# A change to a kernel

A Trainium2 kernel in raw Bass. Each change is traced through the code before it is run; then its result is given, and at the end why.

## The inputs

From the reference program:

~~~python
D_MODEL = 1024
BATCH = 1
SEQ = 1024
DEPTH = 2
DEC_BATCH = 8
DEC_SEQ = 16
PAST_LEN = 128
CHUNK = 64
N_MIXERS = 2
N_A = (DEPTH + 1) // 2
N_B = DEPTH // 2
H_A = 4
DK = D_MODEL // (2 * H_A)
DV = D_MODEL // H_A
QK_W = H_A * DK
V_W = H_A * DV
A_PROJ = 2 * QK_W + 2 * V_W + 2 * H_A
GATE_CAP = 15.0
F_BIAS = 3.0
MLP_CHUNK = 128
G_B = 4
MLP_INNER = 2 * D_MODEL
DG = MLP_INNER // G_B
D_FF = -(-8 * D_MODEL // (3 * 256)) * 256
EPS = 1e-6
kernel_name = 'hybrid_mlstm_chunkmlp_stream_step'
_drawn_inputs = setup_inputs
def setup_inputs(seed: int = 0) -> dict:
    key = jax.random.key(seed)
    ks = jax.random.split(key, 24)
    f32 = jnp.float32
    nrm = lambda k, s, sc: jax.random.normal(k, s, f32) * sc
    a_b_gate = jnp.concatenate([
        nrm(ks[8], (N_A, H_A), 0.1),
        F_BIAS + nrm(ks[9], (N_A, H_A), 0.5)], axis=-1)
    return {
        'x_prompt': nrm(ks[0], (BATCH, SEQ, D_MODEL), 1.0),
        'x_sample': nrm(ks[1], (DEC_BATCH, DEC_SEQ, D_MODEL), 1.0),
        'state_C': nrm(ks[2], (DEC_BATCH, N_A, H_A, DV, DK), 0.1),
        'state_n': nrm(ks[3], (DEC_BATCH, N_A, H_A, DK), 0.5),
        'state_m': nrm(ks[4], (DEC_BATCH, N_A, H_A), 0.5),
        'g_mix': 1.0 + nrm(ks[5], (DEPTH, D_MODEL), 0.02),
        'g_ffn': 1.0 + nrm(ks[6], (DEPTH, D_MODEL), 0.02),
        'g_final': 1.0 + nrm(ks[7], (D_MODEL,), 0.02),
        'a_w_in': nrm(ks[10], (N_A, D_MODEL, A_PROJ), D_MODEL ** -0.5),
        'a_b_gate': a_b_gate,
        'a_g_out': 1.0 + nrm(ks[11], (N_A, V_W), 0.02),
        'a_w_out': nrm(ks[12], (N_A, V_W, D_MODEL), V_W ** -0.5),
        'b_w_in': nrm(ks[13], (N_B, D_MODEL, 2 * MLP_INNER), D_MODEL ** -0.5),
        'b_g_v': 1.0 + nrm(ks[14], (N_B, MLP_INNER), 0.02),
        'b_w_s': nrm(ks[15], (N_B, G_B, MLP_CHUNK, MLP_CHUNK), MLP_CHUNK ** -0.5),
        'b_b_s': 1.0 + nrm(ks[16], (N_B, G_B, MLP_CHUNK), 0.02),
        'b_w_out': nrm(ks[17], (N_B, MLP_INNER, D_MODEL), MLP_INNER ** -0.5),
        'f_w_gu': nrm(ks[18], (DEPTH, D_MODEL, 2 * D_FF), D_MODEL ** -0.5),
        'f_w_down': nrm(ks[19], (DEPTH, D_FF, D_MODEL), D_FF ** -0.5),
    }
def setup_inputs(seed=0):
    import zlib
    import numpy as np
    out = dict(_drawn_inputs(seed))
    spreads = {}
    factors = {'g_ffn': 2.974, 'g_final': 2.865, 'a_g_out': 4.658, 'b_g_v': 2.786, 'b_b_s': 5.418}
    for name, (base, spread) in spreads.items():
        noise = np.random.default_rng([zlib.crc32(name.encode()), seed]).standard_normal(out[name].shape)
        drawn = base * np.exp(spread * noise) if base else spread * noise
        out[name] = __import__('jax').numpy.asarray(drawn.astype(out[name].dtype))
    for name, factor in factors.items():
        out[name] = (out[name] * factor).astype(out[name].dtype)
    return out
~~~

## The kernel

This version passes the check below. Parts that the changes do not touch are left out, as marked.

~~~python
from contextlib import ExitStack
import concourse.bass as bass
import concourse.mybir as mybir
from concourse.alu_op_type import AluOpType as ALU
ACT = mybir.ActivationFunctionType
F32 = mybir.dt.float32
F32R = mybir.dt.float32r
P = 128
D = 1024
KD = D // P
SEQ = 1024
DEC_B, DEC_S = 8, 16
NT = (SEQ + DEC_B * DEC_S) // P
NP = SEQ // P
TOK = NT * P
NG = 3
TG = TOK // NG
TPG = NT // NG
H, DK, DV = 4, 128, 256
QK_W, V_W = H * DK, H * DV
A_PROJ = 2 * QK_W + 2 * V_W + 2 * H
CAP = 15.0
# ... lines 23 to 25 left out
FPG = NF // G_B
# ... lines 27 to 33 stand in the diff
class WeightPhase:
    def __init__(self, before, iterations, slots, back):
        self.base = before.end if before else 0
        self.n, self.slots = len(slots), slots
        self.end = self.base + iterations * self.n
        self.back = back
    def count(self, i, u, add=0):
        return i * self.n + (self.base + u + add)
    def raw(self, u):
        return (self.base + u) % 2
# ... lines 44 to 51 stand in the diff
W_BO = WeightPhase(W_BU, KD // 2, [1, 2, 0, 2], [3, 2, 3, 2])
V_ROUNDS = [range(0, 5), range(5, NT)]
V_BANK = [0, 1, 2, 3, 4, 5, 6, 7, 4]
VW = 2 * P
KH = KD // 2
# ... lines 57 to 121 left out
def build(nc, x_prompt, x_sample, state_C, state_n, state_m, g_mix, g_ffn, g_final,
# ... lines 123 to 126 left out
    with ctx:
        def sb(name, shape, dt=F32, stack=ctx):
            return stack.enter_context(nc.sbuf_tensor(name, shape, dt))
        def sem(name):
            return ctx.enter_context(nc.semaphore(name))
        xT = sb("xT", [P, KD, TOK])
        w_raw = [sb(f"w_raw{r}", [P, KD, P]) for r in range(2)]
        w_hi = [sb(f"w_hi{s}", [P, KD, P], F32R) for s in range(3)]
        w_lo = [sb(f"w_lo{s}", [P, KD, P], F32R) for s in range(3)]
        ident = sb("ident", [P, P])
        ones = sb("ones", [P, P])
        gains = sb("gains", [P, G_ALL])
        r_tok = gains[:, 0:NT]
        tri = sb("tri", [P, P])
        tri_s = sb("tri_s", [P, P])
        eps_t = sb("eps_t", [P, 1])
        with ExitStack() as part:
            xn_hi = sb("xn_hi", [P, KD, TOK], F32R, part)
            xn_lo = sb("xn_lo", [P, KD, TOK], F32R, part)
# ... lines 146 to 166 left out
        sq_late = xs_rows[1][:, n_row - KD * TOK:n_row].rearrange("p (g k t) -> p g k t", g=NG, k=KD)
        def sq_first(where, s):
            at = (s * N_X + X_T2) * n_block
            return xs_rows[where][:, at:at + KD * TG].rearrange("p (k t) -> p k t", k=KD)
        sq_ffn = [[sq_first(0, 0), sq_first(1, 0), sq_first(0, 1)][g] for g in range(NG)]
# ... lines 172 to 180 stand in the diff
        with ExitStack() as part:
            def pa(name, shape, dt=F32):
                return sb(name, shape, dt, part)
            hold_r = pa("hold_r", [P, TOK])
            qT = pa("qT", [P, TOK])
            v_tok = pa("v_tok", [P, NT, DV + 1])
            sig_o = pa("sig_o", [P, 2, TOK])
            dmat = pa("dmat", [P, NT, P])
            qw = pa("qw", [P, TOK])
            with ExitStack() as sub:
                kT = sb("kT", [P, TOK], F32, sub)
                k_tok = sb("k_tok", [P, NT, DK], F32, sub)
# ... lines 193 to 207 left out
            b_first = pa("b_first", [P, DEC_B])
            b_mem = pa("b_mem", [P, DEC_B])
# ... lines 210 to 215 stand in the diff
        num_flat = num[:, :, :].rearrange("p c v -> p (c v)")
# ... lines 217 to 223 stand in the diff
        reset = h_tail[0:H * NT, 3 * P:4 * P]
# ... lines 225 to 246 left out
                rstd_b = sb("rstd_b", [P, TOK], F32, sub)
# ... lines 248 to 255 left out
        ps = [ctx.enter_context(nc.psum_tensor(f"ps{b}", [P, 512], F32)) for b in range(8)]
        def bank(b, n=TG):
            return ps[b % 8][:, 0:n]
        const_ok = sem("const_ok")
        x_loaded = [sem(f"x_loaded{g}") for g in range(NG)]
        rows_loaded = sem("rows_loaded")
        small_loaded = sem("small_loaded")
        xt_pe, xt_dve, xt_act = sem("xt_pe"), sem("xt_dve"), sem("xt_act")
        gains_turned, gains_ready = sem("gains_turned"), sem("gains_ready")
        gt_rms, a_oscaled = sem("gt_rms"), sem("a_oscaled")
        raw_loaded = [sem("raw_loaded0"), sem("raw_loaded1")]
        raw_clear = sem("raw_clear")
        hi_split, split, used = sem("hi_split"), sem("units_split"), sem("units_used")
# ... lines 269 to 276 left out
        squared, summed = sem("squared"), sem("summed")
        r_sum, r_root, r_ready = sem("r_sum"), sem("r_root"), sem("r_ready")
        y_sum, y_root, y_done = sem("y_sum"), sem("y_root"), sem("y_done")
        b_rstd_kept, b_rstd_back = sem("b_rstd_kept"), sem("b_rstd_back")
        n_full, n_hi, n_lo = sem("n_full"), sem("n_hi"), sem("n_lo")
        dve_step = sem("dve_step")
        act_step = sem("act_step")
# ... lines 284 to 290 stand in the diff
        rows_kept, m_back, wi_back, den_sq = sem("rows_kept"), sem("m_back"), sem("wi_back"), sem("den_sq")
        a_ssq, a_fac, a_hlo, a_sqrt = sem("a_ssq"), sem("a_fac"), sem("a_hlo"), sem("a_sqrt")
        wd_mm, wd_add = sem("wd_mm"), sem("wd_add")
# ... lines 294 to 302 left out
        d_add = [sem(f"d_add{x}") for x in range(2)]
# ... lines 304 to 318 left out
        def tok(t, g):
            return t[..., g * TG:(g + 1) * TG]
        def tiles(ap):
            return ap.rearrange("p (c t) -> p c t", c=TPG)
        def wide(t):
            return t[:, :, :].rearrange("p (k a) n -> p k (a n)", a=2)
# ... lines 325 to 338 left out
        def _(sp):
# ... lines 340 to 370 left out
            def head(h):
                def load_vo(u):
                    at = 2 * QK_W + (u % 2) * P + (V_W if u >= 4 else 0)
# ... lines 374 to 381 stand in the diff
                        sp.dma_start(row_kept[2 * k:2 * k + 2].rearrange("h q (c p) -> (h q c) p", p=P),
# ... lines 383 to 385 left out
                    sp.wait_ge(gate_dve, 6)
# ... lines 387 to 450 left out
            for u in range(2 * V_GROUPS):
                sp.wait_ge(split, W_BV.count(0, u, -1))
# ... lines 453 to 459 stand in the diff
# ... lines 460 to 621 left out
        def _(pe):
# ... lines 623 to 636 left out
            def unit_piece(phase, u, g, b, norm=None, frees=None):
                def ready(k):
                    pe.wait_ge(n_lo, lo_done(norm, g, k))
                return passes(bank(b), phase.slots[u], range(KD), lambda k: tok(xn_hi[:, k, :], g),
# ... lines 641 to 654 stand in the diff
            pe.wait_ge(const_ok, 1)
            for c in range(NT):
# ... lines 657 to 664 left out
                for half in range(2):
                    t = 2 * c + half
                    if t >= 8:
                        pe.wait_ge(xt_act if half else xt_dve, (t - 8) // 2 + 1)
                    for k in range(4):
# ... lines 670 to 680 stand in the diff
# ... lines 681 to 693 left out
            def gates_max():
# ... lines 695 to 700 stand in the diff
            def gates_last():
                pe.wait_ge(gate_dve, 4)
                for c0, c1, m in ((0, NP, last), (NP, NT, blk_last)):
                    ins = pe.matmul(by_head(6, 2 * P)[:, :, c0:c1], m[:, :], cm[:, :, c0:c1], start=True, stop=True)
                ins.then_inc(gate_pe, 1)
            def gates_decay():
                pe.wait_ge(gate_dve, 5)
                pe.matmul(ps[6][:, 0:H * DEC_B], ones[:, :], dmat[:, 0, 0:H * DEC_B], start=True, stop=True)
                pe.matmul(ps[6][0:DEC_B, P:P + H], b_first[:, :], pack[:, :, Q_DECAY, NP], start=True, stop=True)\
                    .then_inc(gate_pe, 1)
                rows = pack[:, :, :, :].rearrange("p h q c -> p (h q c)")
                n = 2 * NQ * NT
# ... lines 713 to 784 stand in the diff
                    for c in range(g * TPG, (g + 1) * TPG):
                        ins = pe.matmul(bank(t)[:, (c % TPG) * P:(c % TPG + 1) * P], kT[:, c * P:(c + 1) * P],
# ... lines 787 to 874 left out
            def ffn(layer, n, bank_free):
# ... lines 876 to 885 left out
                def first_piece(kind, c, q):
                    b = first_bank(c, q)
                    for h in range(2):
                        pos = 4 * kind + 2 * c + h
                        def ready(k):
                            if kind == 0 and c == 0:
                                pe.wait_ge(x_los, 40 * layer + KD * q + KH * h + k + 1)
                        pe.wait_ge(left_lo, prepared(layer, 0, pos))
# ... lines 894 to 900 stand in the diff
                        if g == 0:
                            pe.wait_ge(hl, step(i, 8, 7 if first else 5))
# ... lines 903 to 922 left out
                for at, (c, q) in enumerate(FIRST_GATE):
# ... lines 924 to 929 left out
# ... lines 930 to 936 stand in the diff
# ... lines 937 to 959 left out
            def v_half(group, tiles_, h):
                u = 2 * group + h
                pe.wait_ge(split, W_BV.count(0, u, 1))
                for c in tiles_:
                    if h == 0:
                        b = V_BANK[c]
                        if c == NT - 1:
                            pe.wait_ge(bv_gelu, NT * group + V_BANK.index(b) + 1)
                        elif group == 0:
                            pe.wait_ge(d_add[0], N_DOWN * N_FFN + b + 1)
# ... lines 970 to 976 stand in the diff
                        kk = KH * h + k
                        if group == 0:
                            pe.wait_ge(n_lo, lo_done(2, c // TPG, kk))
                        for m, (x, w) in enumerate(((xn_hi, w_hi), (xn_lo, w_hi), (xn_hi, w_lo))):
                            ins = pe.matmul(bank(V_BANK[c], VW), x[:, kk, c * P:(c + 1) * P],
                                            wide(w[W_BV.slots[u]])[:, k, :], start=(kk == 0 and m == 0),
                                            stop=(kk == KD - 1 and m == 2))
                            if c == tiles_[0] and k == 0 and m == 0 and tiles_ is V_ROUNDS[h]:
                                ins.then_inc(used, 1)
                    if h == 1:
                        ins.then_inc(bv_mm, 1)
# ... lines 988 to 1055 left out
            for c in range(NT):
                for half in range(2):
# ... lines 1058 to 1061 left out
                    if t >= 8:
                        pe.wait_ge(yt_act if half else yt_dve, (t - 8) // 2 + 1)
                    pe.wait_ge(n_full, KD * (c // TPG + 1))
                    for k in range(4):
                        ins = pe.transpose(ps[t % 8][:, k * P:(k + 1) * P],
                                           x_gain[:, 4 * half + k, c * P:(c + 1) * P], ident[:, :])
# ... lines 1068 to 1112 stand in the diff
                    act.wait_ge(small_loaded, 32)
                    act.activation(g_bias[:, :], g_bias[:, :], ACT.Copy, scale=1.0 / CAP).then_inc(act_step, 1)
                    act.wait_ge(act_step, 1)
                act.activation(tok(gT[0:2 * H, :], g), bank(GATE_BANKS[g])[0:2 * H, :], ACT.Tanh, bias=g_bias[:, :],
                               scale=1.0 / CAP).then_inc(gt_act, 1)
            act.wait_ge(gt_scaled, 2)
            act.activation(small[:, 1, :, :], small[:, 1, :, :], ACT.Exp, scale=-1.0).then_inc(act_step, 1)
            act.wait_ge(act_step, 2)
            act.activation(small[:, 1, :, :], small[:, 1, :, :], ACT.Ln, bias=ones[:, 0:1]).then_inc(gate_act, 1)
            act.wait_ge(gt_scaled, 3)
# ... lines 1123 to 1138 stand in the diff
                    act.activation(dmat[:, c, :], dmat[:, c, :], ACT.Exp, bias=cur[:, Q_A, c:c + 1], scale=-1.0)\
# ... lines 1140 to 1169 left out
            def ffn(layer, n, gain, added, free):
# ... lines 1171 to 1182 left out
                def squares(g):
                    act.activation(sq_ffn[g], tok(xT[:, :, :], g), ACT.Square).then_inc(squared, 1)
# ... lines 1185 to 1258 left out
                round_first(5, *free[2])
# ... lines 1260 to 1266 stand in the diff
                    round_first(pos, first_mm, 16 * layer + 6)
# ... lines 1268 to 1298 left out
                    body(i, False)
# ... lines 1300 to 1306 stand in the diff
                act.activation(vs[:, n, bass.ds(group * 2, 2), :].rearrange("p f t -> p (f t)"), bank(V_BANK[n], VW),
                               ACT.Gelu_apprx_tanh, scale=r_tok[:, n:n + 1]).then_inc(bv_gelu, 1)
# ... lines 1309 to 1315 stand in the diff
                gelu_v(1, 1, n)
# ... lines 1317 to 1358 left out
            ffn(1, 3, G_FFN + KD, projected,
# ... lines 1360 to 1366 stand in the diff
                act.activation(y_out[:, c, D // 2:D], ps[(2 * c + 1) % 8][:, :], ACT.Copy,
                               scale=r_tok[:, c:c + 1]).then_inc(yt_act, 1)
        @block.vector
        def _(dve):
            n_link = 0
            def link(ins):
                nonlocal n_link
                n_link += 1
# ... lines 1375 to 1383 stand in the diff
            def lower(n, gain, g, k):
# ... lines 1385 to 1397 stand in the diff
                dve.scalar_tensor_tensor(xs_lo[at], quart(xT[:, k, :], q), gains[:, gain + k:gain + k + 1],
                                         xs_hi[at].bitcast(F32), ALU.mult, ALU.subtract).then_inc(x_los, 1)
            def turned(g):
                for c in range(g * TPG, (g + 1) * TPG):
                    dve.wait_ge(xt_pe, 2 * c + 1)
                    dve.tensor_copy(xT[:, 0:4, c * P:(c + 1) * P],
                                    ps[(2 * c) % 8][:, :].rearrange("p (k t) -> p k t", k=4)).then_inc(xt_dve, 1)
                if g == 0:
                    dve.wait_ge(gains_turned, 1)
                    dve.tensor_copy(gains[:, :], ps[6][:, 0:G_ALL]).then_inc(gains_ready, 1)
                    dve.wait_ge(gains_ready, 1)
                dve.wait_ge(xt_dve, TPG * (g + 1))
# ... lines 1410 to 1412 left out
            for _ in range(8):
                dve.drain().then_inc(d_add[0], 1)
                dve.drain().then_inc(d_add[1], 1)
            dve.drain().then_inc(a_fac, 1)
            for g in range(NG):
# ... lines 1418 to 1429 stand in the diff
            dve.wait_ge(gt_tr, 1)
            link(dve.tensor_copy(gtok[:, :, :].rearrange("p c g -> p (c g)"), ps[6][:, 0:NT * 2 * H]))
            ig = gtok[:, :, 0:H].rearrange("p c h -> p h c")
# ... lines 1433 to 1450 stand in the diff
# ... lines 1451 to 1478 left out
            dve.memset(v_tok[:, :, DV:DV + 1], 1.0).then_inc(gate_dve, 1)
            dve.wait_ge(gate_dve, 6)
# ... lines 1481 to 1487 stand in the diff
# ... lines 1488 to 1494 left out
                dve.tensor_copy(nstat[:, 4, 0:DEC_B],
                                dec_s[:, :, :].rearrange("p h b -> p (h b)")[:, bass.ds(h * DEC_B, DEC_B)])
# ... lines 1497 to 1540 stand in the diff
                                  ALU.add).then_inc(a_dargs, 1)
                dve.tensor_tensor(dmat[:, NP, :], rows[:, NP, :], tri_s[:, :], ALU.add).then_inc(a_dargs, 1)
# ... lines 1543 to 1616 left out
                for n in range(24):
                    g, j = n // KD, n % KD
                    dve.wait_ge(wd_mm, h * 24 + n + 1)
                    dve.tensor_tensor(tok(xT[:, j, :], g), tok(xT[:, j, :], g), bank(n % 6), ALU.add)\
                        .then_inc(wd_add, 1)
# ... lines 1622 to 1628 stand in the diff
            def ffn(layer, n, gain):
# ... lines 1630 to 1637 left out
# ... lines 1638 to 1646 stand in the diff
# ... lines 1647 to 1776 left out
            for g in range(NG):
                add_up(2, g)
# ... lines 1779 to 1787 stand in the diff
            with dve.Fori(0, V_GROUPS) as i:
                for c in range(NT):
                    dve.wait_ge(bv_gelu, i * NT + (c + 1))
                    dve.bn_stats(stat[:, c, bass.ds(i, 1), :].rearrange("p o s -> p (o s)"),
                                 vrow[:, c, bass.ds(i * VW, VW)]).then_inc(bv_stat, 1)
# ... lines 1793 to 1922 left out
~~~

## The check

Each version is built for the chip and then run in the instruction-level simulator with its race detector on. The run must end, and the outputs must be finite and agree with the reference within bounds. A version can fail by a data race, a semaphore race, a deadlock, NaN or inf, wrong values, a read of memory that it has not written, or a refusal by the build. The simulator fills memory that was never written with NaN and refuses most reads of bytes that still belong to an earlier tile.

## Change 1, to the kernel above

~~~diff
--- before.py
+++ after.py
@@ -27,7 +27,8 @@
 D_FF = 2816
 EPS = 1e-6
 BIG = 1e30
-GATE_BANKS = [6, 7, 5]
+GATE_BANKS = [3, 4, 5]
+ROW_BANKS = [2, 6, 7]
 FREE_UNITS = 5
 G_OUT, G_MIX, G_FFN, G_FINAL, G_V, G_ALL = 0, KD, 3 * KD, 5 * KD, 6 * KD, 6 * KD + NF
 Q_A, Q_M, Q_WI, Q_EMT, Q_WS, Q_DECAY, NQ = 0, 1, 2, 3, 4, 5, 6
@@ -44,8 +45,10 @@
     def loads(self, i, u):
         return i * (self.n // 2) + ((self.base + u) // 2 + 1)
 N_FFN = D_FF // (2 * P)
-W_GATES = WeightPhase(None, 1, [0], [5])
-W_HEADS = WeightPhase(W_GATES, H, [2, 1, 0, 2, 0, 2, 1, 0], [3, 3, 3, 3, 2, 2, 5, 3])
+W_GATES = WeightPhase(None, 1, [1], [5])
+W_HEADS = WeightPhase(W_GATES, H, [2, 0, 1, 2, 0, 2, 1, 0], [3, 2, 3, 3, 3, 2, 4, 3])
+HEAD_V_BANK = [0, 1, 2, 3, 4, 5, 0, 1, 2]
+HEAD_O_BANK = 3
 V_GROUPS = NF // 2
 W_BV = WeightPhase(W_HEADS, 1, [2 - u % 3 for u in range(2 * V_GROUPS)], [3] * (2 * V_GROUPS))
 W_BU = WeightPhase(W_BV, NF // 4, [1, 0, 2, 0], [3, 2, 3, 2])
@@ -172,9 +175,6 @@
         hold = sb("hold_xn", [P, 2 * KD * TOK])
         with ExitStack() as part:
             rstd_a = sb("rstd_a", [P, TOK], F32, part)
-            hold_q = sb("hold_q", [P, TOK], F32, part)
-            ssum_a = sb("ssum_a", [P, TOK], F32, part)
-            sq_a = sb("sq_a", [P, NG, KD, TG], F32, part)
         with ExitStack() as part:
             sb("hold_x", [P, 7 * TOK], F32, part)
             x_in = sb("x_in", [P, NT, D], F32, part)
@@ -210,6 +210,7 @@
             n_nat = pa("n_nat", [DEC_B, DK])
             g_bias = pa("g_bias", [2 * H, 1])
             g_h = pa("g_h", [P, 2])
+            r_v = pa("r_v", [P, NT])
             nstat = pa("nstat", [P, 6, NT])
             m_out = pa("m_out", [P, 2, H])
             m_in = pa("m_in", [P, H])
@@ -217,7 +218,7 @@
         m_row = num_flat[:, 0:NT * P]
         k_blk = num_flat[:, NT * P:NT * P + DEC_B * DK].rearrange("p (b d) -> p b d", b=DEC_B)
         c_out = qT[:, 0:3 * P].rearrange("p (j v) -> p j v", j=3)
-        v_tmp = dmat[:, :, :].rearrange("p c t -> p (c t)")
+        sq_junk = [sig_o[:, :, :].rearrange("p j t -> p (j t)")[:, j * D:(j + 1) * D] for j in range(2)]
         q_blk = kT[:, 0:DEC_B * P].rearrange("p (b t) -> p b t", b=DEC_B)
         h_tail = hold_h[:, (NT + DEC_B) * (DV + 1) - 4 * P:(NT + DEC_B) * (DV + 1)]
         blk, blk_last, last = (h_tail[:, k * P:(k + 1) * P] for k in range(3))
@@ -284,7 +285,10 @@
         pool_step = sem("pool_step")
         gt_mm, gt_act, gt_scaled, gt_tr, gate_pe, gate_dve, gate_act = (
             sem(x) for x in ("gt_mm", "gt_act", "gt_scaled", "gt_tr", "gate_pe", "gate_dve", "gate_act"))
-        a_mm, a_evac, a_vtmp, a_sig = sem("a_mm"), sem("a_evac"), sem("a_vtmp"), sem("a_sig")
+        a_mm, a_evac, a_sig, v_mm = sem("a_mm"), sem("a_evac"), sem("a_sig"), sem("v_mm")
+        x_squared, x_root, row_inverse, row_diag = (
+            sem(x) for x in ("x_squared", "x_root", "row_inverse", "row_diag"))
+        row_mm, row_ready = sem("row_mm"), sem("row_ready")
         a_tr, a_ktok, a_vtok = sem("a_tr"), sem("a_ktok"), sem("a_vtok")
         t_pe, t_act, t_dve = sem("t_pe"), sem("t_act"), sem("t_dve")
         a_dargs, a_exp, a_qblk, a_kb = (sem(x) for x in ("a_dargs", "a_exp", "a_qblk", "a_kb"))
@@ -374,8 +378,10 @@
                     load(W_HEADS, h, u, a_in[:, :, bass.ds(h * DV + at, P)])
                 for u, col in enumerate((h * DK, h * DK + QK_W)):
                     load(W_HEADS, h, u, a_in[:, :, bass.ds(col, P)])
-                load_vo(2)
-                load_vo(3)
+                for u in (2, 3):
+                    sp.wait_ge(split, W_HEADS.count(h, u, -1))
+                    half = a_in[:, KH * (u - 2):KH * (u - 1), bass.ds(h * DV + 2 * QK_W, DV)]
+                    sp.dma_start(wide(w_raw[W_HEADS.raw(u)]), half).then_inc(raw_loaded[W_HEADS.raw(u)], 16)
                 if type(h) is int:
                     sp.wait_ge(gate_act, 3)
                     for k in range(2):
@@ -453,7 +459,7 @@
                 sp.dma_start(wide(w_raw[W_BV.raw(u)]), b_in[:, KH * (u % 2):KH * (u % 2 + 1),
                                                             INNER + u // 2 * VW:INNER + (u // 2 + 1) * VW])\
                     .then_inc(raw_loaded[W_BV.raw(u)], 16)
-            sp.wait_ge(r_ready, NG * 3)
+            sp.wait_ge(r_ready, NG * 2)
             sp.dma_start(rstd_kept, rstd_b[0:1, :]).then_inc(b_rstd_kept, 16)
             def load_u(i, u):
                 load(W_BU, i, u, b_in[:, :, bass.ds(i * (4 * P) + u * P, P)])
@@ -641,14 +647,11 @@
                               lambda k: tok(xn_lo[:, k, :], g), True, True, g == 0 if frees is None else frees,
                               None if norm is None else ready)
             def sum_all(n, g, b=7):
-                pe.wait_ge(summed, NG * n + g + 1)
-                if g == 2 and n == 0:
-                    pe.wait_ge(r_root, NG * n + 1)
-                pe.matmul(bank(b - (g if n else g % 2)), ones[:, :], tok((rstd_b if n else ssum_a)[:, :], g),
-                          start=True, stop=True).then_inc(r_sum, 1)
+                pe.wait_ge(summed, NG * (n - 1) + g + 1)
+                pe.matmul(bank(b - g), ones[:, :], tok(rstd_b[:, :], g), start=True, stop=True).then_inc(r_sum, 1)
             def row_sums(n, b=6):
                 for c in range(NT):
-                    pe.wait_ge(summed, NG * n + c // TPG + 1)
+                    pe.wait_ge(summed, NG * (n - 1) + c // TPG + 1)
                     ins = pe.matmul(bank(b, NT)[:, c:c + 1], (rstd_b if n == 2 else rstd_f)[:, c * P:(c + 1) * P], ones[:, 0:1],
                                     start=True, stop=True)
                 ins.then_inc(y_sum, 1)
@@ -670,11 +673,18 @@
                         ins = pe.transpose(ps[t % 8][:, k * P:(k + 1) * P],
                                            x_in[:, c, (4 * half + k) * P:(4 * half + k + 1) * P], ident[:, :])
                     ins.then_inc(xt_pe, 1)
+                if c == 2 * TPG - 1:
+                    pe.wait_ge(split, 1)
+                    pe.wait_ge(xt_act, c + 1)
+                    unit_piece(W_GATES, 0, 0, GATE_BANKS[0], 0).then_inc(gt_mm, 1)
             pe.wait_ge(xt_dve, NT)
             pe.wait_ge(xt_act, NT)
-            pe.wait_ge(split, 1)
+            for g in (1, 2):
+                unit_piece(W_GATES, 0, g, GATE_BANKS[g], 0).then_inc(gt_mm, 1)
+            pe.wait_ge(row_diag, 1)
             for g in range(NG):
-                unit_piece(W_GATES, 0, g, GATE_BANKS[g], 0).then_inc(gt_mm, 1)
+                pe.matmul(bank(ROW_BANKS[g]), ones[:, :], tok(dmat[:, :, :].rearrange("p c t -> p (c t)"), g),
+                          start=True, stop=True).then_inc(row_mm, 1)
             lf = small[:, 0, :, :]
             cm = small[:, 3, :, :]
             def by_head(b, at):
@@ -695,6 +705,7 @@
                 pe.wait_ge(gate_dve, 2)
                 pe.transpose(ps[6][0:H * NT, 0:P], small[:, 2, :, :].rearrange("p h c -> p (h c)"), ident[:, :])\
                     .then_inc(gate_pe, 1)
+            def gates_max_back():
                 pe.wait_ge(gate_dve, 3)
                 pe.transpose(ps[6][:, P:P + H * NT], aT[0:H * NT, P:2 * P], ident[0:H * NT, 0:H * NT])\
                     .then_inc(gate_pe, 1)
@@ -713,72 +724,85 @@
                 for k in range(2):
                     ins = pe.transpose(ps[7][0:n, k * P:(k + 1) * P], rows[:, k * n:(k + 1) * n], ident[:, :])
                 ins.then_inc(gate_pe, 1)
-                pe.wait_ge(gate_dve, 6)
-                pe.wait_ge(gate_act, 3)
             def between(n):
-                if n == 0:
-                    sum_all(0, 0, 4)
-                elif n == 1:
-                    sum_all(0, 1, 4)
-                    sum_all(0, 2, 4)
-                elif n == 2:
-                    pe.wait_ge(r_ready, NG)
+                if n == 1:
                     gates_turn()
                 elif n == 3:
                     gates_sums()
                 elif n == 4:
                     gates_max()
                 elif n == 5:
-                    gates_last()
-                    gates_decay()
+                    gates_max_back()
             def head(h):
                 first = type(h) is int
                 def turn(n):
-                    if n < 3:
-                        pe.wait_ge(a_evac, h * 6 + 3 + n + 1)
-                        src = tok(kT[:, :], n)
-                    else:
-                        pe.wait_ge(a_vtmp, h * 6 + (n - 3) + 1)
-                        src = v_tmp[:, (n % 2) * TG:(n % 2 + 1) * TG]
-                    if 2 <= n < 5:
-                        pe.wait_ge(a_ktok, h * 3 + n - 2 + 1)
-                    elif n >= 5:
-                        pe.wait_ge(a_vtok, h * 6 + n - 5 + 1)
+                    pe.wait_ge(a_evac, h * 6 + 3 + n + 1)
+                    if n == 2:
+                        pe.wait_ge(a_ktok, h * 3 + 1)
                     for c in range(TPG):
-                        ins = pe.transpose(bank(6 + n % 2)[:, c * P:(c + 1) * P], src[:, c * P:(c + 1) * P],
+                        ins = pe.transpose(bank(6 + n % 2)[:, c * P:(c + 1) * P], tok(kT[:, :], n)[:, c * P:(c + 1) * P],
                                            ident[:, :])
                     ins.then_inc(a_tr, 1)
-                for u in range(5):
+                def v_half(c, half, begins):
+                    u, b = 2 + half, HEAD_V_BANK[c]
+                    if half == 0:
+                        if c < 6:
+                            pe.wait_ge(a_evac, h * 6 + (c + 1))
+                        else:
+                            pe.wait_ge(a_vtok, h * NT + (c - 5))
+                    for k in range(KH):
+                        kk = KH * half + k
+                        for m, (x, w) in enumerate(((xn_hi, w_hi), (xn_lo, w_hi), (xn_hi, w_lo))):
+                            ins = pe.matmul(bank(b, DV), x[:, kk, c * P:(c + 1) * P],
+                                            wide(w[W_HEADS.slots[u]])[:, k, :], start=(kk == 0 and m == 0),
+                                            stop=(kk == KD - 1 and m == 2))
+                            if begins and k == 0 and m == 0:
+                                ins.then_inc(used, 1)
+                    if half == 1:
+                        ins.then_inc(v_mm, 1)
+                for u in range(2):
                     pe.wait_ge(split, W_HEADS.count(h, u, 1))
                     for g in range(NG):
-                        if u < 2:
-                            pe.wait_ge(wd_add, h * 24 + (3 * u + g + 1))
-                        elif u in (2, 3):
-                            pe.wait_ge(a_evac, h * 6 + 3 * (u - 2) + g + 1)
-                        elif u == 4:
-                            pe.wait_ge(a_vtmp, h * 6 + 3 * (u - 4) + g + 1)
-                        ins = unit_piece(W_HEADS, u, g, 3 * (u % 2) + g)
-                        ins.then_inc(a_mm, 1)
-                        at = 3 * u + g
-                        if first and at < 6:
-                            between(at)
-                        elif first and at == 6:
-                            for n in range(3):
-                                turn(n)
-                        elif 4 <= at < 13 and not (first and at < 7):
-                            turn(at - 4)
+                        if first and u == 0 and g == 2:
+                            pe.wait_ge(row_ready, NG)
+                        pe.wait_ge(wd_add, h * 24 + (3 * u + g + 1))
+                        unit_piece(W_HEADS, u, g, 3 * u + g).then_inc(a_mm, 1)
+                        if first:
+                            between(3 * u + g)
+                for rnd, tiles_ in enumerate(V_ROUNDS):
+                    for half in range(2):
+                        if rnd == 0:
+                            pe.wait_ge(split, W_HEADS.count(h, 2 + half, 1))
+                        for c in tiles_:
+                            v_half(c, half, rnd == half and c == tiles_[0])
+                            if rnd == 0 and half == 0:
+                                if first and c == 0:
+                                    gates_last()
+                                elif first and c == 4:
+                                    gates_decay()
+                                elif not first and c % 2 == 0:
+                                    turn(c // 2)
+                            elif first and rnd == 0 and 1 <= c <= 3:
+                                if c == 1:
+                                    pe.wait_ge(gate_dve, 6)
+                                    pe.wait_ge(gate_act, 3)
+                                turn(c - 1)
+                pe.wait_ge(split, W_HEADS.count(h, 4, 1))
+                for g in range(NG):
+                    pe.wait_ge(a_vtok, h * NT + (HEAD_O_BANK + g + 1))
+                    unit_piece(W_HEADS, 4, g, HEAD_O_BANK + g).then_inc(a_mm, 1)
                 def wait_bank(t):
                     if t >= 8:
                         if TICKETS[t - 8] in BY_ACT:
                             pe.wait_ge(t_act, h * N_ACT + taken(t - 8))
                         else:
                             pe.wait_ge(t_dve, h * N_DVE + taken(t - 8))
-                    elif t < 3:
-                        pe.wait_ge(a_sig, h * 3 + t + 1)
-                    elif t < 6:
-                        pe.wait_ge(a_vtmp, h * 6 + t + 1)
+                    elif t < HEAD_O_BANK:
+                        pe.wait_ge(a_vtok, h * NT + NP - 2 + t + 1)
+                    elif t < HEAD_O_BANK + NG:
+                        pe.wait_ge(a_sig, h * 3 + t - HEAD_O_BANK + 1)
                     else:
-                        pe.wait_ge(a_vtok, h * 6 + 6)
+                        pe.wait_ge(a_ktok, h * 3 + 3)
                 for g in range(NG):
                     t = ticket("s", g)
                     wait_bank(t)
@@ -894,7 +918,7 @@
                         ins = combine(bank(b, QT), pos, block_of(h, q), q // 2, h == 0, h == 1, ready)
                     ins.then_inc(first_mm, 1)
                 def sum_first(g):
-                    pe.wait_ge(summed, NG * n + g + 1)
+                    pe.wait_ge(summed, NG * (n - 1) + g + 1)
                     pe.matmul(bank(7 - g), ones[:, :], tok(rstd_f[:, :], g), start=True, stop=True).then_inc(r_sum, 1)
                 def down(i, first):
                     for g in range(NG):
@@ -930,7 +954,7 @@
                     if at == 6:
                         sum_first(2)
                     if b > 4:
-                        pe.wait_ge(r_root, NG * n + 8 - b)
+                        pe.wait_ge(r_root, NG * (n - 1) + 8 - b)
                     first_piece(0, c, q)
                 for c, q in FIRST_UP:
                     pe.wait_ge(gs, FIRST_GATE.index((c, q)) + 1)
@@ -970,7 +994,7 @@
                         else:
                             pe.wait_ge(bv_gelu, NT * (group - 1) + max(t for t in range(NT) if V_BANK[t] == b) + 1)
                         if group == 1 and b >= 5:
-                            pe.wait_ge(r_root, NG * 2 + 8 - b)
+                            pe.wait_ge(r_root, NG + 8 - b)
                         if group == 0 and b == 7:
                             pe.wait_ge(y_root, 1)
                     for k in range(KH):
@@ -1068,45 +1092,49 @@
                     ins.then_inc(yt_pe, 1)
         @block.scalar
         def _(act):
-            def norm(n, gain, added, dst, squares_free=None, b=7):
-                def squares(g):
-                    act.activation((sq_late if n else sq_a)[:, g, :, :], tok(xT[:, :, :], g), ACT.Square)\
-                        .then_inc(squared, 1)
+            def norm(n, gain, added):
                 for g, k in BY_GROUP:
                     added(g, k)
                     out, says = (xn_hi, n_hi) if n < 4 else (x_gain, n_full)
                     act.activation(tok(out[:, k, :], g), tok(xT[:, k, :], g), ACT.Copy,
                                    scale=gains[:, gain + k:gain + k + 1]).then_inc(says, 1)
-                    if squares_free is None and k == KD - 1:
-                        squares(g)
-                if squares_free is not None:
-                    squares_free()
-                    for g in range(NG):
-                        squares(g)
-                if n > 0:
-                    act.wait_ge(y_sum, n // 2)
-                    act.activation(r_tok[:, :], bank(7 if n == 2 else 6, NT), ACT.Sqrt, bias=eps_t[:, :],
-                                   scale=1.0 / D).then_inc(y_root, 1)
-                    return
-                for g in range(NG):
-                    act.wait_ge(r_sum, NG * n + g + 1)
-                    act.activation(tok(dst[:, :], g), bank(b - g % 2), ACT.Sqrt, bias=eps_t[:, :], scale=1.0 / D)\
-                        .then_inc(r_root, 1)
+                    if k == KD - 1:
+                        act.activation(sq_late[:, g, :, :], tok(xT[:, :, :], g), ACT.Square).then_inc(squared, 1)
+                act.wait_ge(y_sum, n // 2)
+                act.activation(r_tok[:, :], bank(7 if n == 2 else 6, NT), ACT.Sqrt, bias=eps_t[:, :],
+                               scale=1.0 / D).then_inc(y_root, 1)
             def adds(counter, base):
                 return lambda g, k: act.wait_ge(counter, base + KD * g + k + 1)
-            def turned(g, k):
-                if k == 0:
-                    for c in range(g * TPG, (g + 1) * TPG):
-                        act.wait_ge(xt_pe, 2 * c + 2)
-                        act.activation(xT[:, 4:8, c * P:(c + 1) * P],
-                                       ps[(2 * c + 1) % 8][:, :].rearrange("p (k t) -> p k t", k=4), ACT.Copy)\
-                            .then_inc(xt_act, 1)
-                    if g == 0:
-                        act.wait_ge(const_ok, 1)
-                        act.wait_ge(gains_ready, 1)
-                    act.wait_ge(xt_dve, TPG * (g + 1))
-                    act.wait_ge(xt_act, TPG * (g + 1))
-            norm(0, G_MIX, turned, rstd_a, lambda: act.wait_ge(xt_pe, 2 * NT), 4)
+            def row_squares(c):
+                act.wait_ge(x_loaded[c // TPG], 16 * TPG)
+                if c >= 2:
+                    act.wait_ge(x_squared, c - 1)
+                act.activation(sq_junk[c % 2], x_in[:, c, :], ACT.Square, accum_out=r_v[:, c:c + 1]).then_inc(x_squared, 1)
+            for g, ahead, after in ((0, (0, 1), ()), (1, (), (2, 3, 4)), (2, (), (5, 6))):
+                for c in ahead:
+                    row_squares(c)
+                for c in range(g * TPG, (g + 1) * TPG):
+                    act.wait_ge(xt_pe, 2 * c + 2)
+                    act.activation(xT[:, 4:8, c * P:(c + 1) * P],
+                                   ps[(2 * c + 1) % 8][:, :].rearrange("p (k t) -> p k t", k=4), ACT.Copy)\
+                        .then_inc(xt_act, 1)
+                for c in after:
+                    row_squares(c)
+                if g == 0:
+                    act.wait_ge(const_ok, 1)
+                    act.wait_ge(gains_ready, 1)
+                act.wait_ge(xt_dve, TPG * (g + 1))
+                act.wait_ge(xt_act, TPG * (g + 1))
+                for k in range(KD):
+                    act.activation(tok(xn_hi[:, k, :], g), tok(xT[:, k, :], g), ACT.Copy,
+                                   scale=gains[:, G_MIX + k:G_MIX + k + 1]).then_inc(n_hi, 1)
+            row_squares(7)
+            row_squares(8)
+            act.wait_ge(x_squared, NT)
+            act.activation(r_v[:, :], r_v[:, :], ACT.Sqrt, bias=eps_t[:, :], scale=1.0 / D).then_inc(x_root, 1)
+            for g in range(NG):
+                act.wait_ge(row_mm, g + 1)
+                act.activation(tok(rstd_a[:, :], g), bank(ROW_BANKS[g]), ACT.Copy).then_inc(row_ready, 1)
             for g in range(NG):
                 act.wait_ge(gt_rms, g + 1)
                 if g == 0:
@@ -1123,16 +1151,16 @@
             act.activation(pack[:, :, Q_WI:NQ, :], pack[:, :, Q_WI:NQ, :], ACT.Exp).then_inc(gate_act, 1)
             act.wait_ge(gate_pe, 6)
             act.activation(aT[0:2 * NQ * NT, 0:2 * P], ps[7][0:2 * NQ * NT, 0:2 * P], ACT.Copy).then_inc(gate_act, 1)
+            act.wait_ge(row_inverse, 1)
             act.drain().then_inc(c_stored, 1)
             with act.Fori(0, H) as h:
-                for n in range(6):
-                    act.wait_ge(a_tr, h * 9 + 3 + n + 1)
-                    g, j = n % 3, n // 3
-                    act.activation(v_tok[:, g * TPG:(g + 1) * TPG, j * P:(j + 1) * P], tiles(bank(6 + (3 + n) % 2)),
-                                   ACT.Copy).then_inc(a_vtok, 1)
+                for c in range(NT):
+                    act.wait_ge(v_mm, h * NT + (c + 1))
+                    act.activation(v_tok[:, c, 0:DV], bank(HEAD_V_BANK[c], DV), ACT.Copy, scale=r_v[:, c:c + 1])\
+                        .then_inc(a_vtok, 1)
                 for g in range(NG):
                     act.wait_ge(a_oscaled, h * 6 + g + 1)
-                    act.activation(tok(sig_o[:, 0, :], g), bank(g), ACT.Sigmoid).then_inc(a_sig, 1)
+                    act.activation(tok(sig_o[:, 0, :], g), bank(HEAD_O_BANK + g), ACT.Sigmoid).then_inc(a_sig, 1)
                 for c in range(NT):
                     if c == 0 or c == NP:
                         act.wait_ge(a_dargs, h * 2 + (1 if c < NP else 2))
@@ -1260,7 +1288,7 @@
                 block_hi(3)
                 squares(2)
                 for g in range(NG):
-                    act.wait_ge(r_sum, NG * n + g + 1)
+                    act.wait_ge(r_sum, NG * (n - 1) + g + 1)
                     act.activation(tok(rstd_f[:, :], g), bank(7 - g), ACT.Sqrt, bias=eps_t[:, :], scale=1.0 / D)\
                         .then_inc(r_root, 1)
                 for pos in (6, 7):
@@ -1300,7 +1328,7 @@
                 body(N_FFN - 1, True)
             ffn(0, 1, G_FFN, adds(wd_add, 6 + 24 * (H - 1)),
                 [(used, W_HEADS.end + 3), (used, W_HEADS.end + 4), (wd_mm, 24 * H)])
-            norm(2, G_MIX + KD, adds(d_add[0], 8 + 24 * (N_FFN - 1)), rstd_b)
+            norm(2, G_MIX + KD, adds(d_add[0], 8 + 24 * (N_FFN - 1)))
             act.wait_ge(y_done, 1)
             def gelu_v(group, at, n):
                 act.wait_ge(bv_mm, at * NT + (n + 1) if type(at) is not int else NT * at + n + 1)
@@ -1309,7 +1337,7 @@
             for n in range(NT):
                 gelu_v(0, 0, n)
             for g in range(NG):
-                act.wait_ge(r_sum, NG * 2 + g + 1)
+                act.wait_ge(r_sum, NG + g + 1)
                 act.activation(tok(rstd_b[:, :], g), bank(7 - g), ACT.Sqrt, bias=eps_t[:, :], scale=1.0 / D)\
                     .then_inc(r_root, 1)
             for n in range(NT):
@@ -1360,7 +1388,7 @@
                 [(used, W_BO.end - 3 + FREE_UNITS), (used, W_BO.end + FREE_UNITS - 1), (bo_mm, NG * KD)])
             def finished_group(g, k):
                 act.wait_ge(d_add[1], 8 + 24 * (N_FFN - 1) + KD * g + (k + 1 if k < 6 else KD))
-            norm(4, G_FINAL, finished_group, None)
+            norm(4, G_FINAL, finished_group)
             act.wait_ge(y_done, 2)
             for c in range(NT):
                 act.wait_ge(yt_pe, 2 * c + 2)
@@ -1375,9 +1403,9 @@
                 ins.then_inc(dve_step, 1)
                 dve.wait_ge(dve_step, n_link)
             def add_up(n, g):
-                sq, ss = {0: (sq_a[:, g, :, :], ssum_a), 2: (sq_late[:, g, :, :], rstd_b),
+                sq, ss = {2: (sq_late[:, g, :, :], rstd_b),
                           4: (sq_late[:, g, :, :], rstd_f)}.get(n, (sq_ffn[g], rstd_f))
-                dve.wait_ge(squared, NG * n + g + 1)
+                dve.wait_ge(squared, NG * (n - 1) + g + 1)
                 link(dve.tensor_tensor(sq[:, 0:4, :], sq[:, 0:4, :], sq[:, 4:8, :], ALU.add))
                 link(dve.tensor_tensor(sq[:, 0:2, :], sq[:, 0:2, :], sq[:, 2:4, :], ALU.add))
                 dve.tensor_tensor(tok(ss[:, :], g), sq[:, 0, :], sq[:, 1, :], ALU.add).then_inc(summed, 1)
@@ -1385,13 +1413,6 @@
                 dve.wait_ge(n_hi, hi_done(n, g, k))
                 dve.scalar_tensor_tensor(tok(xn_lo[:, k, :], g), tok(xT[:, k, :], g), gains[:, gain + k:gain + k + 1],
                                          tok(xn_hi[:, k, :], g).bitcast(F32), ALU.mult, ALU.subtract).then_inc(n_lo, 1)
-            def invert(n, dst):
-                for g in range(NG):
-                    add_up(n, g)
-                for g in range(NG):
-                    dve.wait_ge(r_root, NG * n + g + 1)
-                    dve.reciprocal(tok(dst[:, :], g), tok(dst[:, :], g)).then_inc(r_ready, 1)
-                dve.wait_ge(r_ready, NG * (n + 1))
             def block_lo(layer, gain, q, k):
                 at = (slice(None), q // 2, block_of(k // KH, q), k % KH, slice(None))
                 dve.wait_ge(x_his, 40 * layer + KD * q + k + 1)
@@ -1418,12 +1439,26 @@
                 turned(g)
                 for k in range(KD):
                     lower(0, G_MIX, g, k)
-            invert(0, rstd_a)
+            dve.wait_ge(x_root, 1)
+            dve.reciprocal(r_v[:, :], r_v[:, :]).then_inc(row_inverse, 1)
+            dve.wait_ge(row_inverse, 1)
+            dve.tensor_tensor(dmat[:, :, :], ident[:, :].unsqueeze(1).to_broadcast([P, NT, P]),
+                              r_v[:, :].unsqueeze(2).to_broadcast([P, NT, P]), ALU.mult).then_inc(row_diag, 1)
+            def times_rms(out, b, g):
+                return dve.tensor_tensor(out, bank(b), tok(rstd_a[:, :], g), ALU.mult)
+            def q_evac(h, g):
+                dve.wait_ge(a_mm, h * 9 + g + 1)
+                dve.scalar_tensor_tensor(tok(qT[:, :], g), bank(g), float(DK) ** -0.5, tok(rstd_a[:, :], g),
+                                         ALU.mult, ALU.mult).then_inc(a_evac, 1)
+            def k_evac(h, g):
+                dve.wait_ge(a_mm, h * 9 + 3 + g + 1)
+                times_rms(tok(kT[:, :], g), 3 + g, g).then_inc(a_evac, 1)
             lf, tmp, a, cm = (small[:, k, :, :] for k in range(4))
             bt, mp, mt, mn = (small[:, k, :, :] for k in range(4, 8))
             for g in range(NG):
                 piece = bank(GATE_BANKS[g])[0:2 * H, :]
                 dve.wait_ge(gt_mm, g + 1)
+                dve.wait_ge(row_ready, g + 1)
                 dve.tensor_tensor(piece, piece, tok(rstd_a[0:2 * H, :], g), ALU.mult).then_inc(gt_rms, 1)
             dve.wait_ge(gt_act, NG)
             dve.tensor_scalar(gT[0:2 * H, :], gT[0:2 * H, :], CAP, None, ALU.mult).then_inc(gt_scaled, 1)
@@ -1433,18 +1468,23 @@
             fg = gtok[:, :, H:2 * H].rearrange("p c h -> p h c")
             link(dve.tensor_scalar(lf, fg, -1.0, None, ALU.mult))
             dve.tensor_tensor(tmp, lf, fg, ALU.max).then_inc(gt_scaled, 1)
+            for g in range(NG):
+                q_evac(0, g)
             dve.wait_ge(gate_act, 1)
             link(dve.tensor_scalar(lf, fg, 0.0, None, ALU.min))
             dve.tensor_tensor(lf, lf, tmp, ALU.subtract).then_inc(gate_dve, 1)
             dve.wait_ge(gate_pe, 1)
             link(dve.tensor_copy(bt, ps[7][:, 0:H * NT].rearrange("p (h c) -> p h c", h=H)))
             dve.tensor_tensor(a, ig, bt, ALU.subtract).then_inc(gate_dve, 1)
+            k_evac(0, 0)
             dve.wait_ge(gate_pe, 2)
             link(dve.tensor_copy(aT[0:H * NT, 0:P], ps[6][0:H * NT, 0:P]))
             dve.tensor_tensor_scan(aT[0:H * NT, P:2 * P], reset[:, :], aT[0:H * NT, 0:P], -BIG, ALU.min, ALU.max)\
                 .then_inc(gate_dve, 1)
+            k_evac(0, 1)
             dve.wait_ge(gate_pe, 3)
             dve.tensor_copy(cm, ps[6][:, P:P + H * NT].rearrange("p (h c) -> p h c", h=H)).then_inc(gate_dve, 1)
+            k_evac(0, 2)
             dve.wait_ge(gate_pe, 4)
             bl, cml = tmp, lf
             link(dve.tensor_copy(bl, ps[7][:, 64:64 + H * NT].rearrange("p (h c) -> p h c", h=H)))
@@ -1481,7 +1521,7 @@
             HEAD_STEPS = 18
             base = n_link
             def head(h):
-                last_head = type(h) is int
+                first_head, last_head = (type(h) is int and h == n for n in (0, H - 1))
                 step = 0
                 def hlink(ins):
                     nonlocal step
@@ -1497,44 +1537,24 @@
                 hlink(dve.tensor_copy(nstat[0:DEC_B, 5, 0:1], dec8[0:DEC_B, bass.ds(h, 1)]))
                 def q(k):
                     return cur[:, k, :].unsqueeze(2)
-                def times_rms(out, b, g):
-                    return dve.tensor_tensor(out, bank(b), tok(rstd_a[:, :], g), ALU.mult)
-                def q_evac(g):
-                    dve.wait_ge(a_mm, h * 15 + g + 1)
-                    dve.scalar_tensor_tensor(tok(qT[:, :], g), bank(g), float(DK) ** -0.5, tok(rstd_a[:, :], g),
-                                             ALU.mult, ALU.mult).then_inc(a_evac, 1)
-                def k_evac(g):
-                    dve.wait_ge(a_mm, h * 15 + 3 + g + 1)
-                    times_rms(tok(kT[:, :], g), 3 + g, g).then_inc(a_evac, 1)
-                def v_evac(n):
-                    dve.wait_ge(a_mm, h * 15 + 6 + n + 1)
-                    if n >= 2:
-                        dve.wait_ge(a_tr, h * 9 + 3 + n - 2 + 1)
-                    times_rms(v_tmp[:, (n + 1) % 2 * TG:((n + 1) % 2 + 1) * TG], n, n % 3).then_inc(a_vtmp, 1)
                 def weigh_k(g):
-                    dve.wait_ge(a_tr, h * 9 + g + 1)
+                    dve.wait_ge(a_tr, h * 3 + g + 1)
                     dve.tensor_tensor(k_tok[:, g * TPG:(g + 1) * TPG, :], tiles(bank(6 + g % 2)),
                                       q(Q_WS)[:, g * TPG:(g + 1) * TPG, :].to_broadcast([P, TPG, P]), ALU.mult)\
                         .then_inc(a_ktok, 1)
                 dve.wait_ge(c_stored, h * 80 + 1)
-                q_evac(0)
-                q_evac(1)
-                q_evac(2)
-                k_evac(0)
-                k_evac(1)
-                weigh_k(0)
-                k_evac(2)
-                weigh_k(1)
-                v_evac(0)
-                weigh_k(2)
-                for n in range(1, 6):
-                    v_evac(n)
+                if not first_head:
+                    for g in range(NG):
+                        q_evac(h, g)
+                    for g in range(NG):
+                        k_evac(h, g)
+                for g in range(NG):
+                    weigh_k(g)
                 dve.tensor_tensor(k_blk, k_tok[:, NP, :].unsqueeze(1).to_broadcast([P, DEC_B, DK]),
                                   b_mem[:, :].unsqueeze(2).to_broadcast([P, DEC_B, DK]), ALU.mult).then_inc(a_kb, 1)
                 for g in range(NG):
-                    dve.wait_ge(a_mm, h * 15 + 12 + g + 1)
-                    times_rms(bank(g), g, g).then_inc(a_oscaled, 1)
-                dve.wait_ge(a_tr, h * 9 + 9)
+                    dve.wait_ge(a_mm, h * 9 + 6 + g + 1)
+                    times_rms(bank(HEAD_O_BANK + g), HEAD_O_BANK + g, g).then_inc(a_oscaled, 1)
                 dve.wait_ge(m_back, h * 16 + 16)
                 rows = m_row.rearrange("p (c t) -> p c t", c=NT)
                 dve.tensor_tensor(dmat[:, 0:NP, :], rows[:, 0:NP, :], tri[:, :].unsqueeze(1).to_broadcast([P, NP, P]),
@@ -1622,7 +1642,8 @@
                     if last_head and n >= KD:
                         block_lo(0, G_FFN, n // KD - 1, n % KD)
                 assert step == HEAD_STEPS, step
-            with dve.Fori(0, H - 1) as h:
+            head(0)
+            with dve.Fori(1, H - 1) as h:
                 head(h)
             head(H - 1)
             n_link = base + HEAD_STEPS * H
@@ -1638,9 +1659,9 @@
                 lows(3)
                 add_up(n, 2)
                 for g in range(NG):
-                    dve.wait_ge(r_root, NG * n + g + 1)
+                    dve.wait_ge(r_root, NG * (n - 1) + g + 1)
                     dve.reciprocal(tok(rstd_f[:, :], g), tok(rstd_f[:, :], g)).then_inc(r_ready, 1)
-                dve.wait_ge(r_ready, NG * (n + 1))
+                dve.wait_ge(r_ready, NG * n)
                 def scale_gate(s, o):
                     dve.tensor_tensor(piece_of(hidden32, s, o), bank(4 * s + o, QT),
                                       quart(rstd_f[:, :], 2 * s + C_OF[o][1]), ALU.mult).then_inc(g_scaled[layer], 1)
@@ -1779,9 +1800,9 @@
             dve.wait_ge(y_root, 1)
             dve.reciprocal(r_tok[:, :], r_tok[:, :]).then_inc(y_done, 1)
             for g in range(NG):
-                dve.wait_ge(r_root, NG * 2 + g + 1)
+                dve.wait_ge(r_root, NG + g + 1)
                 dve.reciprocal(tok(rstd_b[:, :], g), tok(rstd_b[:, :], g)).then_inc(r_ready, 1)
-            dve.wait_ge(r_ready, NG * 3)
+            dve.wait_ge(r_ready, NG * 2)
             for _ in range(6):
                 dve.drain().then_inc(bu_gate, 1)
             vrow = vs[:, :, :, :].rearrange("p c f t -> p c (f t)")
~~~

### Trace

1. Hunks in order.
 - Gate banks become 3, 4, 5; new row banks are 2, 6, 7.
 - Gate weights move to slot 1; head slots become [2,0,1,2,0,2,1,0] with new `back`. New `HEAD_V_BANK` and `HEAD_O_BANK`.
 - `hold_q`, `ssum_a` and `sq_a` go; `r_v` [P,9] arrives; `v_tmp` (in `dmat`) goes; `sq_junk` aliases `sig_o`.
 - `a_vtmp` goes; `v_mm` and the `x_`/`row_` semaphores arrive.
 - SP loads V as two half-K wide units; the r_ready wait becomes 6.
 - PE: norm-0 sums removed, gates piece 0 moved after c=5, row broadcast added, head order rewritten.
 - ACT: row squares, scaled V copies. DVE: diagonal, early q/k evacuation, `head(0)` peeled.
 - squared, summed, r_sum, r_root and r_ready lose three counts throughout.

2. Weight slots. Is each `back` no larger than the distance to the slot's previous user? The global order is gates(1), then 2,0,1,2,0,2,1,0. Steady distances are 3,2,4,3,3,2,4,3; the table has 3,2,3,3,3,2,4,3. For u2 in head 0 the previous user is gates, distance 3, so 3 covers both cases. In head 0, u1 finds slot 0 unused, and waiting on the unit two back asks only that u0 has begun. The next phase starts 2,1,0 at back 3 after u5,u6,u7 = 2,1,0, which agrees.

3. V keeps two units live across both rounds. `used` rises for u2 at round 0, c=0, and for u3 at round 1, c=5 (`rnd == half`). By u3's increment the last u2 matmul, c=8 half 0, is already issued ahead, and the Trainium skill states that MATMULs complete in program order. The increment for u4 likewise follows all of u3. No weight is replaced early.

4. V load: `a_in[:, KH*(u-2):KH*(u-1), ds(h*256+1024, 256)]` is [P,4,256] and matches `wide(w_raw)`. PE uses kk 0..3, then 4..7. Output is 256 fp32, 1 KiB, within one bank, with one start per tile.

5. Transposes against gates. After c=5, t=10,11 sit in banks 2,3. The wait `xt_act >= 6` says bank 3 was copied. Later transposes use 4,5,6,7,0,1, so bank 3 is not struck. Does the early piece block itself? It needs n_lo of group 0, which needs n_hi of group 0, and ACT issues that before group 1. ACT's six copies need only transposes issued already. `split >= 1` comes from lines left out, and nothing printed ties it to a later transpose.

6. Row squares. Calls are 0,1 / 2,3,4 / 5,6 / 7,8: nine columns. The junk halves total 2048 of `sig_o`'s 2304 words. By the printed order `sig_o` spans about words 4617..6921 of the part, and x_in starts at 8064, so junk does not touch x_in. From c=2 each call waits for c-1 completions, which orders reuse of a half. Sqrt waits for 9, reciprocal for x_root, the multiply for row_inverse.

7. `dmat` at about 6921..8073 grazes the first words of x_in. Its write follows x_root, hence all ACT reads, and DVE already waited for transposes through xt_pe. Where `r_v` itself lies, and what Pool or DMA writes over x_in tiles 7 and 8 after the transposes, depends on omitted lines; no conflict is shown.

8. Broadcast: `dmat[p,c,t]=ident[p,t]*r_v[p,c]`; ones times this gives r_v[t,c] in column c*128+t, the layout of `rstd_a`. Banks 2,6,7 were drained by the xt_dve/xt_act waits. Bank 2 is rewritten at u=0,g=2 only after row_ready 3. DVE waits row_ready 1,2,3 before gt_rms, so the gates transposes in 6 and 7 follow those reads.

9. Head-0 cycle hunt. DVE emits gt_scaled 2, then q_evac for a_mm 1..3; PE has issued all three before gates_sums. gate_dve 2 precedes k_evac(0,0), which needs a_mm 4, issued before gates_sums. gates_max runs after a_mm 5, gates_max_back after a_mm 6. gates_last waits gate_dve 4, which precedes k_evac(0,2). gates_decay at c=4 waits gate_dve 5, available after gate_pe 4. SP's u2 and u3 loads stand before its gate_act wait. No cycle in the printed order.

10. Gate banks 3,4,5 are reused by k. gates_turn comes after at=1; the gtok chain rests on tanh of all groups through gt_act 3 and gt_scaled 1. Its body is omitted, so its exact wait is unseen, yet it must consume gT.

11. Bank turnover. V c=0..5 waits a_evac c+1; c=6,7,8 waits a_vtok 9h+1,2,3 for banks 0,1,2. O g waits a_vtok 9h+4,5,6 for banks 3,4,5. Tickets 0,1,2 wait 9h+7,8,9, so all of v_tok is ready by ticket 2. Tickets 3..5 wait a_sig; 6,7 wait a_ktok 3h+3. v_mm rises as c=0..4, then 5..8, matching ACT's order. r_v as an ACT scale is ordered by row_inverse.

12. Counts: a_mm is 3+3+3=9, v_mm 9, a_tr 3, a_vtok 9 per head. Last head h=3: O waits on DVE are 34,35,36, exactly the total. The removed `a_tr h*9+9` guarded v_tmp inside `dmat`; PE no longer reads V there, and a_mm 9h+9 places PE beyond the previous head's reads.

13. The bank 6/7 turns: in later heads turn 2 waits a_ktok 3h+1; turns 0,1 wait the same a_evac positions 4,5. In head 0 the gate_dve 6 and gate_act 3 waits come at c=1, before turn 0.

14. Norm counters: norms 1,2,3 give r_root 3,6,9. Norm 2 uses NG+g+1 on ACT, PE and DVE, SP waits 6; squared and summed for norm 4 start at 9. All shown sites agree. `Fori(1, H-1)` runs heads 1 and 2 between `head(0)` and `head(3)`; HEAD_STEPS*H is still 72.

15. Weighing: slots, banks, counts and scales all close. The riskiest new access is the late ACT read of x_in together with the r_v write; x_root orders it before `dmat`, while other overlays sit in omitted lines. Second is the early q/k write into qT and kT during the gates, ordered after x_root. No certain fault emerges, so the forecast is a pass.

Verdict before the run: it passes the check (chance of passing: 71 in 100).

### Result

The version failed with a data race.

~~~text
RaceCondition: Single-core race (core 0)
READ(k_tok) without proper synchronization with prior op WRITE(k_tok) which is DVE instruction #89, but this READ is only synchronized with DVE instructions through #87.
Prior Instruction I-11608 : DVE TensorTensor wait:S[a_tr]>=3 out=[dt.float32@k_tok_set+768:[[1152, 128], [1, 384]]] in=[dt.float32@ps6_set:[[512, 128], [1, 384]], dt.float32@cur_set+42:[[54, 128], [1, 3], [0, 128]]] op=AluOpType.mult  update:S[a_ktok]++1
Current Instruction I-11609 : DVE TensorTensor out=[dt.float32@num_set+1152:[[2313, 128], [1, 1024]]] in=[dt.float32@k_tok_set+1024:[[1152, 128], [0, 8], [1, 128]], dt.float32@b_mem_set:[[8, 128], [1, 8], [0, 128]]] op=AluOpType.mult  update:S[a_kb]++1
~~~

## Trying a fix

The current instruction writes `k_blk` into `num` and reads `k_tok` tile NP = 8, words 1024 to 1151. The prior write, DVE #89, is `weigh_k(2)`, which fills words 768 to 1151. Its own wait, `a_tr` >= 3, proves only `weigh_k(0)`, #87, since turn 2 waits `a_ktok` h*3+1. The old order put `v_evac(1)` to `v_evac(5)` between them; their `a_tr` waits reached PE turns that had waited for `a_ktok` h*3+3. The change removed those V turns and with them the proof. DVE must wait for all three `a_ktok` counts. The wait belongs directly before the read, in `head`, where it serves every head. Elsewhere `row_inverse` guards `r_v`, and `a_tr` carries the q and k evacuations through `a_evac`; those printed places need no mending.

~~~diff
--- before.py
+++ after.py
@@ -1551,4 +1551,5 @@
                 for g in range(NG):
                     weigh_k(g)
+                dve.wait_ge(a_ktok, h * 3 + 3)
                 dve.tensor_tensor(k_blk, k_tok[:, NP, :].unsqueeze(1).to_broadcast([P, DEC_B, DK]),
                                   b_mem[:, :].unsqueeze(2).to_broadcast([P, DEC_B, DK]), ALU.mult).then_inc(a_kb, 1)
~~~

Each head raises `a_ktok` three times, so h*3+3 is reached exactly when `weigh_k(2)` of that head completes, and tile 8 is then safe to read. All three increments stand before the wait on DVE, so it cannot deadlock. No space or count changes. The remaining risk is another ordering lost with the V turns, or an overlay in omitted lines that the first race hid; the printed order shows none. Chance of passing: 75 in 100.

The patched version passed the check.

The run confirms that the one wait clears the reported pair and that no second fault appears; the patched version was not run on a chip. It cures the fault: the `k_blk` multiply now waits for `weigh_k(2)` to complete, and nothing else changes. The try credits the old order to the `a_tr` waits of `v_evac(1)` to `v_evac(5)`, but `if n >= 2:` leaves `v_evac(1)` without one, and `v_evac(2)` reached only `turn(3)`, behind `a_ktok` h*3+2.

## Why change 1 failed

A later VectorE instruction that reads what an earlier one wrote needs a wait that proves that write's completion, directly or through another engine, or an explicit drain between the two. The Trainium skill, VectorE page, states that the DRAIN does not make a same-engine read-after-write safe.

Before the change, `v_evac(3)` waited for `a_tr` at h*9+5, which is `turn(4)`, and PE issued that turn only after `a_ktok` h*3+3. A chip may be exposed too: the page measured a stale tail where an operation read the tail of what the one before it had just written. This exact shape was not measured.

The trace in hindsight. No step visited the pair. Step 1 reduced the DVE head hunk to "early q/k evacuation". Among removed waits, step 12 named only `a_tr h*9+9`. It passed over `dve.wait_ge(a_tr, h * 9 + 3 + n - 2 + 1)` inside the deleted `v_evac`, and the five multiplies that stood between `weigh_k(2)` and `k_blk`. Step 13 checked `a_ktok` as a guard for banks 6 and 7, not as the completion of `k_tok` for DVE itself.

The printed code was enough. After the change, `for g in range(NG): weigh_k(g)` is followed at once by a read of tile `NP`. With `TPG` = 3, group 2 holds tiles 6 to 8, and no `hlink` and no wait separates the two.

Step 15 therefore looked for the risk in the wrong place, the late read of `x_in` and the early q and k writes. The patched version passed with both left as they were. The per-head counts in step 12 hold.

To carry over. When a change deletes instructions between two operations of one engine's queue, check whether the later one reads what the earlier one writes. Also check whether the deleted block carried, even through another engine, the wait for that write's completion.
